# Two attention blocks with a mixture of 32 experts between them

A Trainium2 kernel in Tile, and a series of changes to it. Each change is traced through the code, then its result is given.

The kernel runs `block1`, then `moe`, then `block2`; most fp32 matmuls are made from `hi` and `lo` float32r parts with three products in `mm3`. In `moe` each expert gathers its token rows from `h1d` by indirect DMA, transposes them with `t128`, streams weights through `ws_get`, and, expert 31 apart, scatters results to `ybuf`. Tokens beyond an expert's 128 places are handled by `overflow`, a runtime `For_i` loop placed before expert `OE` = 26, which loads and splits its own weights. TensorE accumulates in the PSUM tags `mm`, `sc` and `tp`, ScalarE and VectorE evacuate and split, and pools with a fixed number of slots per tag recycle the buffers. Tile dependencies supply the semaphores, and each slot is recycled only when all accesses to its tile are done.

## The inputs

The reference program's inputs, by name, type and shape:

~~~text
x: float32 [1, 512, 1024]
ln_in_g: float32 [1024]
ln_in_b: float32 [1024]
w_in: float32 [1, 1024, 5120]
b_gate: float32 [1, 2048]
lambda_q1: float32 [1, 64]
lambda_k1: float32 [1, 64]
lambda_q2: float32 [1, 64]
lambda_k2: float32 [1, 64]
subln_w: float32 [1, 128]
rel_bias: float32 [1, 8, 257]
w_branch_a: float32 [1, 512, 1024]
w_branch_b: float32 [1, 512, 1024]
w_out: float32 [1, 1024, 1024]
ln1_g: float32 [1, 1024]
ln1_b: float32 [1, 1024]
w_router: float32 [1, 1024, 32]
b_router: float32 [1, 32]
w_exp_in: float32 [1, 32, 1024, 2048]
b_exp_in: float32 [1, 32, 2048]
w_exp_out: float32 [1, 32, 1024, 1024]
b_exp_out: float32 [1, 32, 1024]
ln2_g: float32 [1, 1024]
ln2_b: float32 [1, 1024]
w_in_2: float32 [1, 1024, 4114]
cmp_pos_2: float32 [1, 32, 64]
w_ck1_2: float32 [1, 2048, 128]
w_ck2_2: float32 [1, 128, 64]
w_cv1_2: float32 [1, 2048, 128]
w_cv2_2: float32 [1, 128, 64]
hg_lb_2: float32 [1, 384]
hg_norm_w_2: float32 [1, 384]
w_out_2: float32 [1, 1024, 1024]
ln_g_2: float32 [1, 1024]
ln_b_2: float32 [1, 1024]
rel_bias_2: float32 [32, 6]
~~~

## The kernel

This version passes the check below. Parts that the changes do not touch are left out, as marked.

~~~python
from contextlib import ExitStack
import numpy as np
import concourse.bacc as bacc
import concourse.bass as bass
import concourse.mybir as mybir
import concourse.tile as tile
from concourse._compat import with_exitstack
from concourse.bass_utils import run_bass_kernel_spmd
F32 = mybir.dt.float32
FR = mybir.dt.float32r
BF = mybir.dt.bfloat16
I32 = mybir.dt.int32
U32 = mybir.dt.uint32
AF = mybir.ActivationFunctionType
OP = mybir.AluOpType
AX = mybir.AxisListType
NEG = -1.0e30
ALPHA = 2.0 ** 0.25
NS, NH = 17, 10
LL = 4, 2
CE = 20
LP = 1
HF, SF = 104, 85
GX = 12
OL, OS, OL2, OS2, OE = 1, 1, 3, 1, 26
PK = (0, 2)
GMAX = 7.0 * (1.0 + float(np.tanh(7.0 * 0.851)))
def f(ap):
    return ap.bitcast(F32)
def mix_in(main, fill, nm, nf):
    i = j = 0
    for _ in main:
        i += 1
        while j * nm < i * nf:
            j += 1
            if next(fill, 1):
                break
    for _ in fill:
        pass
class K:
    def __init__(self, tc, ctx, a, out, dbg):
        self.tc, self.nc, self.a, self.out, self.dbg = tc, tc.nc, a, out, dbg
        E = ctx.enter_context
        self.const = E(tc.tile_pool(name="const", bufs=1))
        self.S = E(tc.tile_pool(name="S", bufs=NS))
        self.W = E(tc.tile_pool(name="W", bufs=2))
        self.P = E(tc.tile_pool(name="P", bufs=2, space=bass.MemoryType.PSUM))
        self.D = E(tc.tile_pool(name="D", bufs=1, space=bass.MemoryType.DRAM))
        self.n = 0
        self.ws_init()
    def uid(self, s):
        self.n += 1
        return f"{s}_{self.n}"
    def slot(self, shape, dt=FR, name="s"):
        small = int(np.prod(shape[1:])) <= 1024
        return self.S.tile(shape, dt, name=self.uid(name), tag="H" if small else "S", bufs=NH if small else NS)
    def ps(self, shape, tag, bufs):
        return self.P.tile(shape, F32, name=self.uid(tag), tag=tag, bufs=bufs)
    def mm(self, shape=(128, 512)):
        return self.ps(list(shape), "mm", 4)
    def tp(self, shape=(128, 4, 128)):
        return self.ps(list(shape), "tp", 2)
    def sc(self, shape=(128, 512)):
        return self.ps(list(shape), "sc", 2)
    def w(self, shape, dt, tag, bufs=2):
        return self.W.tile(shape, dt, name=self.uid(tag), tag=tag, bufs=bufs)
    def mm3(self, out, l, r, start, stop, **kw):
        (lh, ll), (rh, rl) = l, r
        mm = self.nc.tensor.matmul
        mm(out, lh, rh, start=start, stop=False, **kw)
        mm(out, lh, rl, start=False, stop=False, **kw)
        mm(out, ll, rh, start=False, stop=stop, **kw)
    def mm3s(self, ops, start, stop):
        for x, y in ((0, 0), (0, 1), (1, 0)):
            for out, l, r in ops:
                self.nc.tensor.matmul(out, l[x], r[y], start=start and x == y, stop=stop and x == 1)
    def split(self, src, hi, lo, scale=1.0):
        nc = self.nc
        nc.scalar.activation(hi, src, AF.Copy, scale=scale)
        if scale == 1.0:
            nc.vector.tensor_tensor(lo, src, f(hi), op=OP.subtract)
        else:
            nc.vector.scalar_tensor_tensor(lo, src, scale, f(hi), op0=OP.mult, op1=OP.subtract)
    def ws_init(self):
        self.plan, self.raws, self.ready = [], [], []
        self.ws_ld = self.ws_sp = self.ws_used = 0
        self.look_l, self.look_s = 2, 1
        self.ws_cap = 1 << 30
    def ws_add(self, shape, *pieces):
        self.plan.append((shape, pieces))
    def ws_cols(self, w, c0, n):
        w3 = w.rearrange("(k p) c -> p k c", p=128)[:, :, c0:c0 + n]
        self.ws_add([128, w3.shape[1], n], (lambda r: r, w3))
# ... lines 94 to 111 left out
    def ws_get(self):
        i = self.ws_used
        self.ws_used += 1
        self.ws_pump(i + 1 + self.look_s + self.look_l, i + 1 + self.look_s)
        r = self.ready[i]
        self.ready[i] = None
        return r
    def gb(self, g, b):
        t = self.slot([128, 2, 1024], F32, "gb")
        for i, n in enumerate((g, b)):
            ap = self.a[n]
            self.nc.sync.dma_start(t[:, i, :], bass.AP(tensor=ap.tensor, offset=ap.offset, ap=[[0, 128], [1, 1024]]))
        return t[:, 0, :], t[:, 1, :]
    def consts(self):
        nc, c = self.nc, self.const
        t = self.w([128, 512], I32, "s")
        nc.gpsimd.iota(t[:, :128], pattern=[[1, 128]], base=0, channel_multiplier=-1)
        self.ident = c.tile([128, 128], F32, name="ident")
        nc.vector.tensor_scalar(self.ident, t[:, :128], 0.0, None, op0=OP.is_equal)
        self.ones = c.tile([128, 128], F32, name="ones")
        nc.vector.memset(self.ones, 1.0)
        self.eps = c.tile([128, 1], F32, name="eps")
        nc.vector.memset(self.eps, 1e-5)
        self.mhalf = c.tile([128, 8], F32, name="mhalf")
        nc.vector.memset(self.mhalf, -0.5)
    def dists(self):
        nc = self.nc
        self.dist = self.slot([128, 512], F32, "dist")
        t2 = self.w([128, 512], I32, "s")
        nc.gpsimd.iota(t2, pattern=[[1, 512]], base=-384, channel_multiplier=-1)
        nc.scalar.activation(self.dist, t2, AF.Abs)
    def ln(self, x, g, b, out, pool=1):
# ... lines 144 to 153 left out
        for i in range(2):
# ... lines 155 to 157 left out
            (nc.gpsimd if i < pool else nc.vector).tensor_tensor(out[:, sl], out[:, sl], b[:, sl], op=OP.add)
    def transp(self, src, i, hi, lo):
        nc = self.nc
        for g in range(2):
            tp = self.tp()
            for k in range(4):
                nc.tensor.transpose(tp[:, k, :], src[:, (4 * g + k) * 128:(4 * g + k + 1) * 128], self.ident)
            self.split(tp, hi[g][:, :, i * 128:(i + 1) * 128], lo[g][:, :, i * 128:(i + 1) * 128])
    def block1(self):
# ... lines 167 to 177 left out
        def gate_cols(n):
            jj, t, x = n // 4, n // 2 % 2, n % 2
            self.ws_cols(w_in, 3072 + t * 1024 + jj * 256 + 128 * x, 128)
# ... lines 181 to 205 left out
        hd = self.D.tile([512, 1024], F32, name="hd")
# ... lines 207 to 214 left out
        def proj_t(ps, w, c):
            for k in range(8):
                self.mm3(ps, (w[0][:, k, c:c + 128], w[1][:, k, c:c + 128]), rt(k), k == 0, k == 7)
                yield
# ... lines 219 to 240 left out
        def scores(qk, i, biases):
            kl = (i + 1) * 128
            sc = [self.sc() for _ in range(2)]
            q = slice(i * 128, i * 128 + 128)
            ps = [slice(0, 64), slice(64, 128)]
            self.mm3s([(sc[s][:, :kl], (qk[p, 0, 0, q], qk[p, 0, 1, q]), (qk[p, 1, 0, :kl], qk[p, 1, 1, :kl]))
                       for s, p in enumerate(ps)], True, True)
            return [self.softmax_exp(sc[s], kl, biases[s][:, 512 - kl:]) for s in range(2)]
# ... lines 249 to 257 left out
            def finish(i, p0):
                self.pT(p0, i, aT)
                yield
                self.pv(o, i, lambda kt: vt[:, kt, vc], aT)
# ... lines 262 to 300 left out
            def finish(i, ps):
                for s, p0 in enumerate(ps):
                    self.pT(p0, i, aTs[s])
                yield
                for s in range(2):
                    self.pv(o[s], i, lambda kt: vt[:, kt, vc], aTs[s])
                    yield
# ... lines 308 to 325 left out
        def gate(n):
            jj, t, x = n // 4, n // 2 % 2, n % 2
            if n % 4 == 0:
                gts[jj] = self.slot([128, 2, 2, 512], F32, "gt")
            ps = self.mm()
            yield from proj_t(ps, self.ws_get(), 0)
            j = 8 * t + 2 * jj + x
            nc.scalar.activation(gts[jj][:, t, x, :], ps, AF.Tanh, scale=0.5, bias=hbg[:, j:j + 1])
# ... lines 334 to 354 left out
        def fill(u):
            if u < 7:
                yield from unit_proj(u + 1)
            for n in range(u, GX if u == 7 else u + 1):
                yield from gate(n)
# ... lines 360 to 374 left out
        sub = c.tile([128, 1], F32, name="sub")
        nc.scalar.dma_start(sub, a["subln_w"].rearrange("(p o) -> p o", o=1))
        bgate = c.tile([128, 16], F32, name="bgate")
        nc.scalar.dma_start(bgate, a["b_gate"])
        lamj = self.w([128, 512], F32, "s")[:, :64]
        lams = c.tile([128, 4], F32, name="lams")
# ... lines 381 to 384 left out
        nlam = c.tile([128, 1], F32, name="nlam")
        nc.vector.scalar_tensor_tensor(nlam, lams[:, 1:2], -0.2, lams[:, 0:1], op0=OP.add, op1=OP.subtract)
        nc.vector.tensor_scalar(sub, sub, 0.8, None, op0=OP.mult)
        hbg = c.tile([128, 16], F32, name="hbg")
        nc.vector.tensor_scalar(hbg, bgate, 0.5, None, op0=OP.mult)
        for u in range(8):
            if u == 2:
                rbd = self.D.tile([128, 8, 384], F32, name="rbd")
                nrb0 = c.tile([128, 8], F32, name="nrb0")
# ... lines 394 to 427 left out
        h1d = self.D.tile([512, 1024], F32, name="h1d")
        self.h1d = h1d
        def sink(i, h1):
            tk = slice(128 * i, 128 * i + 128)
            nc.scalar.dma_start(h1d[tk, :], h1)
            if self.dbg == "h1":
                nc.sync.dma_start(self.out[tk, :], h1)
            self.route(i, h1)
            nc.scalar.activation(self.acc[i // 2][:, i % 2, :], h1, AF.Copy, scale=ALPHA)
# ... lines 437 to 440 left out
        def w_in(e):
            for k in range(8):
                self.ws_add([128, 2048], (lambda r: r, a["w_exp_in"][e, k * 128:(k + 1) * 128, :]))
        def w_out(e):
            for k in range(4):
                self.ws_add([128, 2, 1024], (lambda r: r, a["w_exp_out"][e, k * 256:(k + 1) * 256, :]
                                             .rearrange("(k p) c -> p k c", p=128)))
# ... lines 448 to 454 left out
    def moe_consts(self):
# ... lines 456 to 458 left out
        self.br = c.tile([128, 32], F32, name="br")
        ap = a["b_router"]
        nc.scalar.dma_start(self.br, bass.AP(tensor=ap.tensor, offset=ap.offset, ap=[[0, 128], [1, 32]]))
        it = self.w([128, 512], I32, "s")
        nc.gpsimd.iota(it[:, :128], pattern=[[1, 128]], base=1, channel_multiplier=0)
        self.iota1 = c.tile([128, 128], F32, name="iota1")
        nc.vector.tensor_copy(self.iota1, it[:, :128])
        self.iota32 = c.tile([128, 32], F32, name="iota32")
        nc.vector.tensor_scalar(self.iota32, self.iota1[:, :32], -1.0, None, op0=OP.add)
        it = self.w([128, 512], I32, "s")
        nc.gpsimd.iota(it[:, :128], pattern=[[1, 128]], base=0, channel_multiplier=-1)
        self.tri = c.tile([128, 128], BF, name="tri")
        nc.vector.tensor_scalar(self.tri, it[:, :128], 0.0, None, op0=OP.is_gt)
        self.onesb = c.tile([128, 128], BF, name="onesb")
        nc.vector.memset(self.onesb, 1.0)
        self.pidx = c.tile([128, 1], F32, name="pidx")
        nc.vector.tensor_scalar(self.pidx, it[:, 0:1], -1.0, None, op0=OP.mult)
        self.pbig = c.tile([128, 1], F32, name="pbig")
        nc.vector.tensor_scalar(self.pbig, self.pidx, 65536.0, None, op0=OP.add)
        self.pidx1 = c.tile([128, 1], F32, name="pidx1")
        nc.vector.tensor_scalar(self.pidx1, self.pidx, 1.0, None, op0=OP.add)
        e64 = c.tile([64, 32], FR, name="e64")
        for i in range(2):
            sl = slice(32 * i, 32 * i + 32)
            nc.vector.tensor_copy(e64[sl, :], self.ident[sl, sl])
        self.e64 = e64
        self.selb = c.tile([128, 4, 32], BF, name="selb")
        self.posm = c.tile([128, 4, 32], F32, name="posm")
        self.V = c.tile([128, 4, 32, 4], BF, name="V")
# ... lines 488 to 490 left out
        self.gk = c.tile([128, 4, 4], F32, name="gk")
        self.gate_in = {}
        self.G = c.tile([128, 4, 32], F32, name="G")
        self.ybuf = self.D.tile([2048, 1024], F32, name="ybuf")
        self.identb = c.tile([128, 128], BF, name="identb")
        nc.vector.tensor_copy(self.identb, self.ident)
    def oh4(self, ixf):
        oh = self.w([128, 4, 32], F32, "oh4", 1)
        self.nc.vector.tensor_tensor(oh, self.iota32[:, None, :].to_broadcast([128, 4, 32]),
                                     ixf[:, :, None].to_broadcast([128, 4, 32]), op=OP.is_equal)
        return oh
    def route(self, i, h1):
# ... lines 503 to 515 left out
        nc.vector.max(out=mx, in_=lg)
        ix = self.w([128, 8], U32, "ix")
        nc.vector.max_index(out=ix, in_max=mx, in_values=lg)
        ixf = self.w([128, 4], F32, "ixf", 4)
        nc.vector.tensor_copy(ixf, ix[:, 0:4])
        oh = self.oh4(ixf)
        sel = self.w([128, 32], F32, "sel")
# ... lines 523 to 525 left out
        for j in range(i + 1):
            nc.tensor.matmul(pp[:, :32], self.tri if j == i else self.onesb, self.selb[:, j, :], start=j == 0, stop=j == i)
        nc.vector.scalar_tensor_tensor(self.posm[:, i, :], pp[:, :32], 1.0, sel, op0=OP.add, op1=OP.mult)
        cs = self.w([128, 32], F32, "cs")
# ... lines 530 to 533 left out
    def gates_of(self, i):
# ... lines 535 to 539 left out
        sm = self.w([128, 1], F32, "gsm")
        nc.scalar.activation(g4, mx[:, 0:4], AF.Exp, bias=nm, accum_out=sm)
        nc.vector.reciprocal(sm, sm)
        nc.vector.tensor_scalar(g4, g4, sm, None, op0=OP.mult)
# ... lines 544 to 555 left out
    def moe_bias(self):
        nc, a = self.nc, self.a
        raw = self.slot([64, 2048], F32, "braw")
        for i in range(2):
            nc.scalar.dma_start(raw[32 * i:32 * i + 32, :], a["b_exp_in"])
        self.bin = self.slot([64, 2048], FR, "bin")
        nc.scalar.activation(self.bin, raw, AF.Copy)
        nc.vector.tensor_tensor(raw[32:64, :], raw[32:64, :], f(self.bin[32:64, :]), op=OP.subtract)
        nc.scalar.activation(self.bin[32:64, :], raw[32:64, :], AF.Copy)
        self.bout = self.slot([32, 1024], F32, "bout")
        nc.scalar.dma_start(self.bout, a["b_exp_out"])
# ... lines 567 to 571 left out
    def acc_bias(self):
        nc = self.nc
        for i in range(4):
# ... lines 575 to 578 left out
            for n in range(2):
                pb = self.sc()
                nsl = slice(512 * n, 512 * n + 512)
                nc.tensor.matmul(pb, gT, self.bout[:, nsl], start=True, stop=True)
                av = self.acc[i // 2][:, i % 2, nsl]
                nc.vector.tensor_tensor(av, av, pb, op=OP.add)
    def onehot(self, e):
        oh = self.w([128, 4, 128], BF, "oh", 1)
        self.nc.vector.tensor_tensor(oh, self.iota1[:, None, :].to_broadcast([128, 4, 128]),
                                     self.posm[:, :, e:e + 1].to_broadcast([128, 4, 128]), op=OP.is_equal)
        return oh
    def moe_index(self, e):
        return self.slots_of(self.onehot(e), [self.V[:, i, e, :] for i in range(4)])
    def slots_of(self, oh, V):
        nc = self.nc
        ps = self.tp()
        for i in range(4):
            nc.tensor.matmul(ps[:, 0, :4], oh[:, i, :], V[i], start=i == 0, stop=i == 3)
        ixf = self.w([128, 2], F32, "sxf")
        nc.vector.tensor_reduce(out=ixf[:, 1:2], in_=ps[:, 0, 0:4], axis=AX.X, op=OP.add)
        nc.vector.tensor_reduce(out=ixf[:, 0:1], in_=ps[:, 0, 0:3], axis=AX.X, op=OP.add)
        ix = self.w([128, 2], I32, "sx", 6)
        nc.vector.tensor_scalar(ix, ixf, self.pbig, None, op0=OP.add)
        return ix.bitcast(U32)
    def moe_gather(self, e, ix):
        nc = self.nc
        xg = self.xg[e % 2]
        nc.gpsimd.indirect_dma_start(out=xg, out_offset=None, in_=self.h1d[:, :],
                                     in_offset=bass.IndirectOffsetOnAxis(ap=ix[:, 0:1], axis=0),
                                     bounds_check=511, oob_is_err=False)
        return xg
    def t128(self, src, scale=1.0):
        nc = self.nc
        xT = [self.slot([128, 8, 128], FR, "xT") for _ in range(2)]
        for g in range(2):
            tp = self.tp()
            for k in range(4):
                nc.tensor.transpose(tp[:, k, :], src[g][:, k * 128:(k + 1) * 128], self.ident)
            ks = slice(4 * g, 4 * g + 4)
            self.split(tp, xT[0][:, ks, :], xT[1][:, ks, :], scale)
        return xT
    def moe_h(self, xT, ones, brow, get):
        nc = self.nc
        hb = [self.mm() for _ in range(4)]
        for n in range(4):
            nc.tensor.matmul(hb[n], ones, brow[:, n * 512:(n + 1) * 512], start=True, stop=False)
        for k in range(8):
            wh, wl = get()
            for n in range(4):
                nsl = slice(n * 512, n * 512 + 512)
                self.mm3(hb[n], (xT[0][:, k, :], xT[1][:, k, :]), (wh[:, nsl], wl[:, nsl]), False, k == 7)
        return hb
    def swiglu(self, hb):
        nc = self.nc
        r = []
        for n in range(2):
            t = self.w([128, 512], F32, "s", 2)
            nc.scalar.activation(t, hb[n], AF.Tanh, scale=0.851)
            u = self.w([128, 512], F32, "p", 4)
            nc.scalar.activation(u, hb[2 + n], AF.Identity, bias=1.0)
            nc.vector.scalar_tensor_tensor(t, t, 1.0, hb[n], op0=OP.add, op1=OP.mult)
            nc.vector.tensor_scalar(u, u, 8.0, -6.0, op0=OP.min, op1=OP.max)
            nc.vector.scalar_tensor_tensor(u, t, GMAX, u, op0=OP.min, op1=OP.mult)
            r.append(u)
        return r
    def moe_y(self, aT, get):
        yb = [self.sc() for _ in range(2)]
        for k2 in range(4):
            wh, wl = get()
            for kk in range(2):
                k = 2 * k2 + kk
                for n in range(2):
                    nsl = slice(n * 512, n * 512 + 512)
                    self.mm3(yb[n], (aT[0][:, k, :], aT[1][:, k, :]), (wh[:, kk, nsl], wl[:, kk, nsl]), k == 0, k == 7)
        return yb
    def y_out(self, yb, ix):
        nc = self.nc
        y = self.slot([128, 1024], F32, "h4")
        for n in range(2):
            nc.scalar.copy(y[:, n * 512:n * 512 + 512], yb[n])
        self.moe_scatter(y, ix)
    def moe_scatter(self, y, ix):
        self.nc.gpsimd.indirect_dma_start(out=self.ybuf[:, :], out_offset=bass.IndirectOffsetOnAxis(ap=ix[:, 1:2], axis=0),
                                          in_=y, in_offset=None, bounds_check=2047, oob_is_err=False)
    def plane(self, k):
        r = []
        for i in range(4):
            yp = self.slot([128, 1024], F32, "yp")
            self.nc.gpsimd.dma_start(yp, self.ybuf[k * 512 + i * 128:k * 512 + i * 128 + 128, :])
            r.append(yp)
        return k, r
    def combine(self, k, yp):
        for i in range(4):
            av = self.acc[i // 2][:, i % 2, :]
            if k in PK:
                self.nc.scalar.activation(yp[i], yp[i], AF.Copy, scale=self.gk[:, i, k:k + 1])
                self.nc.gpsimd.tensor_tensor(av, av, yp[i], op=OP.add)
            else:
                self.nc.vector.scalar_tensor_tensor(av, yp[i], self.gk[:, i, k:k + 1], av, op0=OP.mult, op1=OP.add)
    def count(self):
        nc, c = self.nc, self.const
        pc = self.sc()
        for i in range(4):
            nc.tensor.matmul(pc[:, :32], self.onesb, self.selb[:, i, :], start=i == 0, stop=i == 3)
        self.xb = xb = c.tile([128, 32], F32, name="xb")
# ... lines 684 to 686 left out
        self.nx = c.tile([128, 2], F32, name="nx")
        nc.vector.tensor_reduce(out=self.nx[:, 0:1], in_=xb, axis=AX.X, op=OP.add)
        nxi = c.tile([128, 2], I32, name="nxi")
        nc.vector.tensor_copy(nxi[:, 0:1], self.nx[:, 0:1])
        self.nxi = nxi
    def overflow(self, free):
        nc, a = self.nc, self.a
        n = nc.values_load(self.nxi[0:1, 0:1], min_val=0, max_val=16)
        with self.tc.For_i(0, n, 1) as j:
# ... lines 696 to 702 left out
            nc.vector.tensor_tensor(le, le, self.xb, op=OP.mult)
            nc.vector.tensor_reduce(out=bf, in_=le, axis=AX.X, op=OP.add)
            nc.vector.tensor_tensor(bf, jf, bf, op=OP.subtract)
            nc.vector.tensor_scalar(bf, bf, 1.0, 128.0, op0=OP.add, op1=OP.mult)
            ei = self.w([128, 1], I32, "ovi", 1)
            nc.vector.tensor_copy(ei, ef)
            er = nc.sync.value_load(ei[0:1, 0:1], min_val=0, max_val=31)
            nc.vector.tensor_scalar(oe, self.iota32, ef, None, op0=OP.is_equal)
            pr = t[:, 128:256].rearrange("p (i e) -> p i e", i=4)
            pos = t[:, 4:8]
            oeb = oe[:, None, :].to_broadcast([128, 4, 32])
            nc.vector.tensor_tensor(pr, self.posm, oeb, op=OP.mult)
            nc.vector.tensor_reduce(out=pos, in_=pr, axis=AX.X, op=OP.add)
            nc.vector.tensor_scalar(pos, pos, bf, None, op0=OP.subtract)
            oh = self.w([128, 4, 128], BF, "oh", 1)
            nc.vector.tensor_tensor(oh, self.iota1[:, None, :].to_broadcast([128, 4, 128]),
                                    pos[:, :, None].to_broadcast([128, 4, 128]), op=OP.is_equal)
            V = self.w([128, 4, 4], BF, "ovV", 1)
            nc.vector.tensor_copy(V, self.V[:, :, 0, :])
            nc.vector.tensor_scalar(V[:, :, 0], pos, -1.0, self.pidx1, op0=OP.mult, op1=OP.add)
            nc.vector.tensor_tensor(pr, self.V[:, :, :, 3], oeb, op=OP.mult)
            nc.vector.tensor_reduce(out=t[:, 8:12], in_=pr, axis=AX.X, op=OP.add)
            nc.vector.tensor_copy(V[:, :, 3], t[:, 8:12])
            ix = self.slots_of(oh, [V[:, i, :] for i in range(4)])
            x = self.moe_gather(free, ix)
            xT = self.t128([x[:, :512], x[:, 512:]])
            nc.vector.tensor_scalar(ecol, self.pidx, 32.0, -32.0, op0=OP.is_ge, op1=OP.mult)
            nc.vector.tensor_tensor(ecol, ecol, self.pidx, op=OP.add)
            e64 = self.w([64, 2], FR, "ove", 1)
            nc.vector.tensor_scalar(e64[:, 0:1], ecol[:64, :], ef[:64, :], None, op0=OP.is_equal)
            raw, hi, lo = self.slot([128, 2048], F32, "oraw"), self.slot([128, 2048], FR, "ohi"), self.slot([128, 2048], FR, "olo")
            def get(w, k, shape):
                v = [x if len(shape) == 2 else x.rearrange("p (k c) -> p k c", k=2) for x in (raw, hi, lo)]
                nc.sync.dma_start(v[0], w)
                self.split(*v)
                return v[1:]
            w1 = a["w_exp_in"][bass.ds(er, 1)].rearrange("o (k p) c -> p (o k) c", p=128)
            w2 = a["w_exp_out"][bass.ds(er, 1)].rearrange("o (k p) c -> p (o k) c", p=128)
            it = iter(range(8))
            def get1():
                k = next(it)
                return get(w1[:, k, :], k, [128, 2048])
            it2 = iter(range(4))
            def get2():
                k = next(it2)
                return get(w2[:, 2 * k:2 * k + 2, :], k, [128, 2, 1024])
            hb = self.moe_h(xT, e64[:, 0:1].to_broadcast([64, 128]), self.bin, get1)
            aT = self.t128(self.swiglu(hb), 0.5)
            self.y_out(self.moe_y(aT, get2), ix)
    def moe(self):
        nc = self.nc
        self.look_l, self.look_s = LL
        self.ws_cap = self.moe_end
        self.ws_pump(self.ws_used + 5, self.ws_used + 1)
        ix, xg, xT = {}, {}, {}
        for e in range(2):
            ix[e] = self.moe_index(e)
            xg[e] = self.moe_gather(e, ix[e])
        x0 = xg.pop(0)
        xT[0] = self.t128([x0[:, :512], x0[:, 512:]])
        aT = None
        def y(e):
            self.y_out(self.moe_y(aT, self.ws_get), ix.pop(e))
        for e in range(32):
            if e == OE:
                self.overflow(e % 2)
            if e + 2 < 32:
                ix[e + 2] = self.moe_index(e + 2)
                xg[e + 2] = self.moe_gather(e + 2, ix[e + 2])
            if e == CE:
                self.block2_consts()
            if e == 1:
                for i in range(4):
                    self.gates_of(i)
                self.acc_bias()
                self.count()
            pl = {30: (0,), 31: (1,)}.get(e, ())
            if e == 31:
                oh = self.onehot(31)
                tp = self.tp()
                for i in range(4):
                    nc.tensor.matmul(tp[:, i, :], oh[:, i, :], self.identb, start=True, stop=True)
                ohT = self.slot([128, 512], FR, "ohT")
                nc.scalar.copy(ohT, tp.rearrange("p i t -> p (i t)"))
                y(30)
            pl = [self.plane(k) for k in pl]
            hb = self.moe_h(xT.pop(e), self.e64[:, e:e + 1].to_broadcast([64, 128]), self.bin, self.ws_get)
            for x in pl:
                self.combine(*x)
            r = self.swiglu(hb)
            if 0 < e < 31:
                y(e - 1)
            if e == 31:
                pl = [self.plane(k) for k in (2, 3)]
            aT = self.t128(r, 0.5)
            if e + 1 < 32:
                x1 = xg.pop(e + 1)
                xT[e + 1] = self.t128([x1[:, :512], x1[:, 512:]])
        self.ws_cap = self.moe_end + 2
        yb = self.moe_y(aT, self.ws_get)
        for x in pl:
            self.combine(*x)
        yt = self.slot([128, 2, 1024], FR, "yt")
        for n in range(2):
            nsl = slice(512 * n, 512 * n + 512)
            self.split(yb[n], yt[:, 0, nsl], yt[:, 1, nsl])
        def last(i):
            for n in range(2):
                nsl = slice(512 * n, 512 * n + 512)
                ps = self.mm()
                for x in range(2):
                    nc.tensor.matmul(ps, ohT[:, 128 * i:128 * i + 128], yt[:, x, nsl], start=x == 0, stop=x == 1)
                av = self.acc[i // 2][:, i % 2, nsl]
                nc.vector.scalar_tensor_tensor(av, ps, self.G[:, i, 31:32], av, op0=OP.mult, op1=OP.add)
        self.moe_last = last
    def softmax_exp(self, sc, kl, bias):
        nc = self.nc
        s = self.w([128, 512], F32, "s", 2)
        mn = self.w([128, 1], F32, "mn", 4)
        nc.vector.tensor_tensor_reduce(s[:, :kl], sc[:, :kl], bias, op0=OP.add, op1=OP.min, scale=1.0, scalar=3e38,
                                       accum_out=mn)
        p = self.w([128, 512], F32, "p", 4)
        sm = self.w([128, 1], F32, "sm", 6)
        nc.scalar.activation(p[:, :kl], s[:, :kl], AF.Exp, scale=-1.0, bias=mn, accum_out=sm)
        return p, sm
    def pT(self, p, i, aT):
        tp = self.tp()
        for kt in range(i + 1):
            self.nc.tensor.transpose(tp[:, kt, :], p[:, kt * 128:(kt + 1) * 128], self.ident)
        kl = 128 * i + 128
        self.nc.scalar.copy(aT[:, i, :kl], tp.rearrange("p k t -> p (k t)")[:, :kl])
    def pv(self, o, i, v, aT, start=True, stop=True):
        for kt in range(i + 1):
            self.nc.tensor.matmul(o[:, i * 128:(i + 1) * 128], v(kt), aT[:, i, kt * 128:(kt + 1) * 128],
                                  start=start and kt == 0, stop=stop and kt == i)
    def block2_plan(self):
        w, a = self.a["w_in_2"], self.a
        c0 = 0
        for n in [256] * 2 + [128] * 10 + [256, 128, 18] + [128] * 4 + ["w_ck1_2", "w_cv1_2"] + [128] * 11:
            if isinstance(n, str):
                for x in range(2):
                    self.ws_add([128, 8, 128], (lambda r: r, a[n][1024 * x:1024 * x + 1024].rearrange("(k p) c -> p k c", p=128)))
            else:
                self.ws_cols(w, c0, n)
                c0 += n
        for n in range(4):
            self.ws_cols(a["w_out_2"], n * 256, 256)
    def block2_consts(self):
# ... lines 851 to 853 left out
        self.tmask = c.tile([128, 6, 64], mybir.dt.uint8, name="tmask")
        nc.vector.tensor_copy(self.tmask.rearrange("p a b -> p (a b)"), cs[:, :384])
        self.triI = c.tile([128, 128], F32, name="triI")
        nc.vector.tensor_copy(self.triI, cs[:, 384:512])
        lb = c.tile([128, 6, 3], F32, name="lb")
        nc.scalar.dma_start(lb[:, 0, :], a["hg_lb_2"])
        self.hnw = c.tile([128, 3], F32, name="hnw")
# ... lines 861 to 871 left out
    def block2_bias(self):
# ... lines 873 to 878 left out
        self.t5d = self.D.tile([128, 6, 384], F32, name="t5d")
        self.t5f = c.tile([128, 6], F32, name="t5f")
        for h in range(6):
            ps = self.sc()
            nc.tensor.matmul(ps[:, :384], tb[:, h:h + 1].to_broadcast([32, 128]), t5, start=True, stop=True)
            v = vec[:, h % 4, :]
            nc.scalar.activation(v, ps[:, :384], AF.Copy, scale=-1.0)
# ... lines 886 to 899 left out
    def block2(self):
        nc, a = self.nc, self.a
        TT, TS, STT, ACT = nc.vector.tensor_tensor, nc.vector.tensor_scalar, nc.vector.scalar_tensor_tensor, nc.scalar.activation
        t2c = self.slot([128, 896], F32, "t2c")
        self.pmask, self.smask, self.sbig, self.m01 = t2c[:, :128], t2c[:, 128:256], t2c[:, 256:384], t2c[:, 384:]
        nc.sync.dma_start(t2c, a["cst"][:, 512:])
        xTh = [self.slot([128, 4, 512], FR, "xTh") for _ in range(2)]
        xTl = [self.slot([128, 4, 512], FR, "xTl") for _ in range(2)]
        x2d = self.D.tile([512, 1024], F32, name="x2d")
        g, b = self.gb("ln2_g", "ln2_b")
        rt = lambda k: (xTh[k // 4][:, k % 4, :], xTl[k // 4][:, k % 4, :])
        rtt = lambda k, i: (xTh[k // 4][:, k % 4, i * 128:(i + 1) * 128], xTl[k // 4][:, k % 4, i * 128:(i + 1) * 128])
        self.look_l, self.look_s = 1, 1
        self.ws_cap = len(self.plan)
        T = {}
        def hv_proj(i, w):
            ps = self.mm()
            for x in range(2):
                for k in range(8):
                    self.mm3(ps[:, 256 * x:256 * x + 256], rtt(k, i), (w[x][0][:, k, :], w[x][1][:, k, :]), k == 0, k == 7)
            nc.scalar.copy(T["hv"][:, i, :], ps)
        for i in range(4):
            self.moe_last(i)
        for i in range(4):
# ... lines 924 to 926 left out
            if self.dbg == "x2":
                nc.sync.dma_start(self.out[i * 128:(i + 1) * 128, :], x2)
            self.transp(x2, i, xTh, xTl)
            if i == 0:
# ... lines 931 to 937 left out
        def proj_t(n=128):
            w = self.ws_get()
            ps = self.mm()
            for k in range(8):
                self.mm3(ps[:n], (w[0][:, k, :], w[1][:, k, :]), rt(k), k == 0, k == 7)
                yield
            self.pj = ps
        def P_fq(j):
            T["hj", j] = self.slot([128, 4, 512], F32, "hj")
            yield from proj_t()
            nc.vector.tensor_copy(T["hj", j][:, 0, :], self.pj)
            yield from proj_t()
            nc.scalar.copy(T["hj", j][:, 1, :], self.pj)
# ... lines 951 to 989 left out
        def P_compress():
# ... lines 991 to 993 left out
            for t in range(2):
                yield from proj_t()
                Yr = self.slot([128, 16, 2, 32], F32, "Yr")
                Y = self.slot([128, 16, 2, 64], FR, "Y")
# ... lines 998 to 1048 left out
        def P_nq():
            nq = [self.slot([128, 2, 2, 512], FR, "nq") for j in range(2)]
            T["nq"] = [nq[j // 2][:, j % 2] for j in range(3)]
            for j in range(3):
                yield from proj_t()
                self.split(self.pj, T["nq"][j][:, 0, :], T["nq"][j][:, 1, :], scale=-0.125)
        def silu(dst):
            t = self.w([128, 512], F32, "s", 2)
            ACT(t, self.pj, AF.Tanh, scale=0.5)
            STT(dst, t, 1.0, self.pj, op0=OP.add, op1=OP.mult)
        mT = {}
        def mslot(j):
            q = j // 4
            if q not in mT:
                mT[q] = self.slot([128, 4, 512], FR, "mTh"), self.slot([128, 4, 512], FR, "mTl")
            return mT[q][0][:, j % 4, :], mT[q][1][:, j % 4, :]
        def P_zh():
            for j in range(3):
                yield from proj_t()
                z = self.slot([128, 512], F32, "z")
                silu(z)
                tp = self.tp()
                for c in range(4):
                    nc.tensor.transpose(tp[:, c, :], T["ho"][:, j, 128 * c:128 * c + 128], self.ident)
                t = self.w([128, 512], F32, "p", 4)
                STT(t, tp.rearrange("p c t -> p (c t)"), self.hnw[:, j:j + 1], z, op0=OP.mult, op1=OP.mult)
                self.split(t, *mslot(5 + j), scale=0.5)
        def P_z():
            z4, z1 = self.slot([128, 4, 512], F32, "z4"), self.slot([128, 512], F32, "z1")
            T["z"] = [z4[:, x, :] for x in range(4)] + [z1]
            for j in range(5):
                yield from proj_t()
                silu(T["z"][j])
        def mix(j, o):
            t = self.w([128, 512], F32, "p", 4)
            for s in range(2):
                hp = slice(64 * s, 64 * s + 64)
                TT(t[hp], T["z"][j][hp], o[s][hp], op=OP.mult)
            self.split(t, *mslot(j), scale=0.5)
        def hgrn():
            T["ho"] = self.slot([128, 3, 512], F32, "ho")
            lb = self.lb
            for j in range(3):
# ... lines 1092 to 1101 left out
                B = f_
# ... lines 1103 to 1126 left out
                for lv in range(6):
                    half = 2 << lv
                    L = S4[:, 2 + lv % 2, :]
# ... lines 1130 to 1132 left out
                    R = Bv[:, :, 0, half - 1:half].to_broadcast([128, 4 * nb, half])
# ... lines 1134 to 1151 left out
                QK = self.slot([128, 2, 512], F32, "hw")
# ... lines 1153 to 1159 left out
                D = self.w([128, 4], F32, "hD")
# ... lines 1161 to 1168 left out
                S = self.w([128, 128], F32, "hS", 2)
# ... lines 1170 to 1172 left out
                for c in range(4):
                    cs = slice(128 * c, 128 * c + 128)
                    if c < 3:
                        U = self.sc()
# ... lines 1177 to 1199 left out
        def stick():
            c0 = (0, 0, 384, 640)
            def pair():
                return self.slot([128, 2, 512], F32, "sa"), self.slot([128, 2, 768], F32, "sb")
            def at(p, kt, x=slice(None)):
                return p[kt > 0][:, x, c0[kt]:c0[kt] + 512 - 128 * kt]
            for j in range(2):
# ... lines 1207 to 1253 left out
        def nsa():
            pc = self.slot([128, 3, 4, 2, 32], F32, "pc")
            for j in range(3):
                ps = self.sc((128, 4, 64))
                for i in range(4):
                    q = slice(128 * i, 128 * i + 128)
                    self.mm3(ps[:, i, :], (T["nq"][j][:, 0, q], T["nq"][j][:, 1, q]), (T["kc"][:, 0, :], T["kc"][:, 1, :]),
                             True, True)
                TT(pc[:, j].rearrange("p i s n -> p i (s n)"), ps, self.biasc[:, j].rearrange("p i s n -> p i (s n)"), op=OP.add)
                yield
# ... lines 1264 to 1278 left out
            for j in range(3):
                biases = []
                for s in range(2):
                    h = 3 * s + j
                    bias = self.w([128, 512], F32, "bias", 3)
                    nc.gpsimd.tensor_copy(bias[:, 0:256], self.t5f[:, h:h + 1].to_broadcast([128, 256]))
                    d = self.t5d
                    nc.sync.dma_start(bias[:, 256:512], bass.AP(tensor=d.tensor, offset=d.offset + 384 * h + 127,
                                                                ap=[[6 * 384 - 1, 128], [1, 256]]))
                    biases.append(bias)
                tp = self.tp()
                for i in range(4):
# ... lines 1291 to 1295 left out
                for s in range(2):
                    nc.tensor.matmul(o[s], T["vc"], pcT, start=True, stop=False)
                aTs = [[self.slot([128, 4, 512], F32, "aT") for _ in range(2)] for _ in range(2)]
                def finish(i, br, ps):
                    for s, p0 in enumerate(ps):
                        self.pT(p0, i, aTs[br][s])
                    yield
                    for s in range(2):
                        self.pv(o[s], i, lambda kt: T["v"][:, br, kt, :], aTs[br][s], False, br == 1 and i == 3)
                        yield
                last = None
                for i in range(4):
                    kl = (i + 1) * 128
                    qs = slice(128 * i, 128 * i + 128)
                    for br in range(2):
                        sc = [self.sc() for _ in range(2)]
                        kk = T["k"]
                        self.mm3s([(sc[s][:, :kl], (T["nq"][j][hp, 0, qs], T["nq"][j][hp, 1, qs]),
                                    (kk[hp, br, 0, :kl], kk[hp, br, 1, :kl]))
                                   for s, hp in enumerate((slice(0, 64), slice(64, 128)))], True, True)
                        ps = []
                        for s in range(2):
# ... lines 1318 to 1329 left out
        def chain(*gs):
            for x in gs:
                yield from x
# ... lines 1333 to 1340 left out
        if self.dbg == "mixed":
            for k in range(8):
                t = self.w([128, 512], F32, "p", 4)
                TT(t, f(mT[k // 4][0][:, k % 4, :]), f(mT[k // 4][1][:, k % 4, :]), op=OP.add)
                nc.sync.dma_start(self.out[k * 128:(k + 1) * 128, :], t)
            return
        hs = [self.slot([128, 2, 1024], F32, "hr") for _ in range(2)]
        self.out_proj([mT[q][0] for q in range(2)], [mT[q][1] for q in range(2)], x2d, hs, "ln_g_2", "ln_b_2",
                      lambda i, y: nc.sync.dma_start(self.out[128 * i:128 * i + 128, :], y))
    def out_proj(self, mTh, mTl, res, hs, gn, bn, sink):
        nc = self.nc
        g, b = self.gb(gn, bn)
        for n2 in range(2):
# ... lines 1354 to 1356 left out
            for i in range(4):
                tk = slice(i * 128, i * 128 + 128)
                h = hs[i // 2][:, i % 2, :]
                if n2 == 0:
                    nc.scalar.dma_start(h, res[tk, :])
                ps = self.mm()
                for n in range(2):
                    for k in range(8):
                        self.mm3(ps[:, n * 256:n * 256 + 256], (mTh[k // 4][:, k % 4, tk], mTl[k // 4][:, k % 4, tk]),
                                 (wo[n][0][:, k, :], wo[n][1][:, k, :]), k == 0, k == 7)
                hn = h[:, n2 * 512:n2 * 512 + 512]
# ... lines 1368 to 1375 left out
@with_exitstack
def tile_kernel(ctx: ExitStack, tc: tile.TileContext, a, out, dbg=None):
    k = K(tc, ctx, a, out, dbg)
    k.block1()
    if dbg not in ("attn", "merged", "h1"):
        k.moe()
        k.block2()
# ... lines 1383 to 1394 left out
    def pair(c0):
        return [c0 + 64 * h + d for h in (0, 3, 1, 4, 2, 5) for d in range(64)]
    def span(c0, n):
        return list(range(c0, c0 + n))
# ... lines 1399 to 1403 left out
    r["w_out_2"] = r["w_out_2"][pair(0) + span(384, 640)]
    r["cmp_pos_2"] = r["cmp_pos_2"].reshape(16, 128).T
    r["hg_lb_2"] = r["hg_lb_2"].reshape(3, 128).T
    r["hg_norm_w_2"] = r["hg_norm_w_2"].reshape(3, 128).T
    r["cst"], r["t5"] = shape_constants()
    return {n: np.ascontiguousarray(v) for n, v in r.items()}
def shape_constants():
    p, t = np.arange(128)[:, None], np.arange(128)[None, :]
    m = []
    for lv in range(6):
        h = 2 << lv
        m.append(((p // (2 * h) == t // (2 * h)) & (p % (2 * h) < h))[:, np.arange(128) % (2 * h) >= h])
    m.append(p >= t)
    m.append((p // 2 == t // 2) & (p <= t))
    m.append(p < t)
    m.append(-NEG * (p >= t))
    m.append(np.broadcast_to(np.arange(512)[None, :] % 128 != 0, (128, 512)))
    cst = np.concatenate(m, axis=1).astype(np.float32)
    rel = 255 - np.arange(384)
    n = np.maximum(rel, 0)
    large = 16 + (np.log(np.maximum(n, 1).astype(np.float32) / 16) / np.float32(np.log(8.0)) * 16).astype(np.int32)
    bucket = np.where(n < 16, n, np.clip(large, 0, 31))
    t5 = ((np.arange(32)[:, None] == bucket[None, :]) & (rel >= 0)[None, :]).astype(np.float32)
    return cst, t5
def build(arrs, out_shape=(512, 1024), dbg=None):
    nc = bacc.Bacc("TRN2", target_bir_lowering=False, num_devices=1)
    aps = {}
    for n, v in arrs.items():
        aps[n] = nc.dram_tensor(f"in_{n}_dram", v.shape, mybir.dt.from_np(v.dtype), kind="ExternalInput").ap()
    o = nc.dram_tensor("out_0_dram", out_shape, F32, kind="ExternalOutput").ap()
    with tile.TileContext(nc) as tc:
        tile_kernel(tc, aps, o, dbg)
    return nc
def kernel(**inputs):
    arrs = lay_out(inputs)
    nc = build(arrs)
    r = run_bass_kernel_spmd(nc, [{f"in_{n}_dram": v for n, v in arrs.items()}], core_ids=[0])
    return r.results[0]["out_0_dram"].reshape(1, 512, 1024)
~~~

## The check

Each version is built for the chip and then run in the instruction-level simulator with its race detector on. The run must end, and the outputs must be finite and agree with the reference within bounds. A version can fail by a data race (a PSUM bank conflict among them), a semaphore race, a deadlock, NaN or inf, wrong values, a read of memory that it has not written, or a refusal by the build. The simulator fills memory that was never written with NaN and refuses most reads of bytes that still belong to an earlier tile. Tile gives a tile its slot at its first write; tiles of one tag take their slots in the order in which the code first writes them, while other ready work may be reordered; a deadlock over slots is found when the kernel is built.

## Change 1, to the kernel above

~~~diff
--- before.py
+++ after.py
@@ -622,11 +622,12 @@
         hb = [self.mm() for _ in range(4)]
         for n in range(4):
             nc.tensor.matmul(hb[n], ones, brow[:, n * 512:(n + 1) * 512], start=True, stop=False)
-        for k in range(8):
+        k = n = 0
+        while k < 8:
             wh, wl = get()
-            for n in range(4):
-                nsl = slice(n * 512, n * 512 + 512)
-                self.mm3(hb[n], (xT[0][:, k, :], xT[1][:, k, :]), (wh[:, nsl], wl[:, nsl]), False, k == 7)
+            for c in range(0, wh.shape[1], 512):
+                self.mm3(hb[n], (xT[0][:, k, :], xT[1][:, k, :]), (wh[:, c:c + 512], wl[:, c:c + 512]), False, k == 7)
+                k, n = k + n // 3, (n + 1) % 4
         return hb
     def swiglu(self, hb):
         nc = self.nc
@@ -643,13 +644,14 @@
         return r
     def moe_y(self, aT, get):
         yb = [self.sc() for _ in range(2)]
-        for k2 in range(4):
+        k = n = 0
+        while k < 8:
             wh, wl = get()
-            for kk in range(2):
-                k = 2 * k2 + kk
-                for n in range(2):
-                    nsl = slice(n * 512, n * 512 + 512)
-                    self.mm3(yb[n], (aT[0][:, k, :], aT[1][:, k, :]), (wh[:, kk, nsl], wl[:, kk, nsl]), k == 0, k == 7)
+            if len(wh.shape) == 3:
+                wh, wl = (x.rearrange("p k c -> p (k c)") for x in (wh, wl))
+            for c in range(0, wh.shape[1], 512):
+                self.mm3(yb[n], (aT[0][:, k, :], aT[1][:, k, :]), (wh[:, c:c + 512], wl[:, c:c + 512]), k == 0, k == 7)
+                k, n = k + n, 1 - n
         return yb
     def y_out(self, yb, ix):
         nc = self.nc
@@ -730,25 +732,17 @@
             nc.vector.tensor_tensor(ecol, ecol, self.pidx, op=OP.add)
             e64 = self.w([64, 2], FR, "ove", 1)
             nc.vector.tensor_scalar(e64[:, 0:1], ecol[:64, :], ef[:64, :], None, op0=OP.is_equal)
-            raw, hi, lo = self.slot([128, 2048], F32, "oraw"), self.slot([128, 2048], FR, "ohi"), self.slot([128, 2048], FR, "olo")
-            def get(w, k, shape):
-                v = [x if len(shape) == 2 else x.rearrange("p (k c) -> p k c", k=2) for x in (raw, hi, lo)]
-                nc.sync.dma_start(v[0], w)
-                self.split(*v)
-                return v[1:]
             w1 = a["w_exp_in"][bass.ds(er, 1)].rearrange("o (k p) c -> p (o k) c", p=128)
             w2 = a["w_exp_out"][bass.ds(er, 1)].rearrange("o (k p) c -> p (o k) c", p=128)
-            it = iter(range(8))
-            def get1():
-                k = next(it)
-                return get(w1[:, k, :], k, [128, 2048])
-            it2 = iter(range(4))
-            def get2():
-                k = next(it2)
-                return get(w2[:, 2 * k:2 * k + 2, :], k, [128, 2, 1024])
-            hb = self.moe_h(xT, e64[:, 0:1].to_broadcast([64, 128]), self.bin, get1)
+            it = iter([w[:, k, c:c + 512] for w in (w1, w2) for k in range(8) for c in range(0, w.shape[2], 512)])
+            def get():
+                raw, hi, lo = self.w([128, 512], F32, "bias", 3), self.w([128, 512], FR, "p", 4), self.w([128, 512], FR, "p", 4)
+                nc.sync.dma_start(raw, next(it))
+                self.split(raw, hi, lo)
+                return hi, lo
+            hb = self.moe_h(xT, e64[:, 0:1].to_broadcast([64, 128]), self.bin, get)
             aT = self.t128(self.swiglu(hb), 0.5)
-            self.y_out(self.moe_y(aT, get2), ix)
+            self.y_out(self.moe_y(aT, get), ix)
     def moe(self):
         nc = self.nc
         self.look_l, self.look_s = LL
~~~

The change makes `moe_h` and `moe_y` walk weight pieces in 512-column steps, and makes `overflow` stream 512-column pieces through the rotating `bias` and `p` tiles. Two things are to be checked: whether the `k`, `n` counters give every piece its own contraction block, PSUM tile and start and stop flags, and whether the four `p` slots serve `hi`, `lo` and `swiglu`'s `u` without a circular wait.

`k, n = k + n // 3, (n + 1) % 4` uses the old `n`, so `k` rises only after `n` = 3. A 2048-column `ws_get` piece makes four such steps; `overflow` lists 32 `w1` pieces, `k` outer and `c` inner, one step each. Every `hb[n]` is opened by its bias matmul and closed at `k == 7`. In `moe_y`, `k + n, 1 - n` makes two steps per `k`, matching flattened [128, 2, 1024] pieces and the 16 `w2` pieces. Each `yb[n]` starts once and stops once.

The body writes 64 `p` tiles in `moe_h`, two `u`, then 32 in `moe_y`. A pair is freed by its own `mm3`, which needs no later `p` tile. The first `u` needs `hb[2]`, finished by piece 30 of 0 to 31; that piece's two slots go to the two `u`.

The transposes in `t128` read `u` and need no `p` slot. The first `w2` pair takes piece 31's slots, and its `mm3` waits for `aT`, which among the `p` tiles needs only the two `u`. Expert 25's own `u` tiles are last read by the `t128` that precedes `overflow` in the code, so the block can start with all four `p` slots free. Every wait points at an earlier tile, so no circle forms.

Verdict: it passes the check.

Result: the version passed the check.

## Change 2, on top of change 1

~~~diff
--- before.py
+++ after.py
@@ -732,17 +732,25 @@
             nc.vector.tensor_tensor(ecol, ecol, self.pidx, op=OP.add)
             e64 = self.w([64, 2], FR, "ove", 1)
             nc.vector.tensor_scalar(e64[:, 0:1], ecol[:64, :], ef[:64, :], None, op0=OP.is_equal)
+            raw, hi, lo = self.slot([128, 1024], F32, "oraw"), self.slot([128, 1024], FR, "ohi"), self.slot([128, 1024], FR, "olo")
             w1 = a["w_exp_in"][bass.ds(er, 1)].rearrange("o (k p) c -> p (o k) c", p=128)
             w2 = a["w_exp_out"][bass.ds(er, 1)].rearrange("o (k p) c -> p (o k) c", p=128)
-            it = iter([w[:, k, c:c + 512] for w in (w1, w2) for k in range(8) for c in range(0, w.shape[2], 512)])
+            def pieces():
+                for k in range(8):
+                    for n in range(2):
+                        yield w1[:, k, n * 1024:n * 1024 + 1024]
+                for k in range(8):
+                    yield w2[:, k, :]
+            it = pieces()
             def get():
-                raw, hi, lo = self.w([128, 512], F32, "bias", 3), self.w([128, 512], FR, "p", 4), self.w([128, 512], FR, "p", 4)
                 nc.sync.dma_start(raw, next(it))
                 self.split(raw, hi, lo)
                 return hi, lo
+            def get2():
+                return [x[:, None, :] for x in get()]
             hb = self.moe_h(xT, e64[:, 0:1].to_broadcast([64, 128]), self.bin, get)
             aT = self.t128(self.swiglu(hb), 0.5)
-            self.y_out(self.moe_y(aT, get), ix)
+            self.y_out(self.moe_y(aT, get2), ix)
     def moe(self):
         nc = self.nc
         self.look_l, self.look_s = LL
~~~

The change replaces `overflow`'s rotating 512-column tiles with three reused 1024-column slots, and hands `moe_y` its pieces as three-dimensional views through `get2`. Two things are to be checked: whether the `NH` slots of tag `H` hold `oraw`, `ohi` and `olo` beside every tile live at `OE`, and whether the order of `pieces` matches the `k`, `n` order of `moe_h` and `moe_y`.

`slot` picks tag `H`, with `NH` = 10, when the free size is at most 1024, so `raw`, `hi` and `lo` all land there. The body's other printed `H` tiles are two `xT` from each of two `t128` calls and `h4` in `y_out`: eight in all. At `e == OE`, expert 25's `aT` pair awaits `y(25)`, and `xT[26]`, built at the end of iteration 25, awaits `moe_h`. That leaves 10 − 4 = 6.

The `For_i` block is one scheduling unit and starts only when the slots its body uses are free: at least eight against six. The four held tiles are released by expert 26's `moe_h` and by `y(25)`, both later in the code. Those write `mm` and `sc` tiles, and the block's own `moe_h` and `moe_y` must first-write those tags before them. The block waits for them and they wait for the block.

The order of `pieces` is sound: two 1024-column `w1` pieces cover `n` = 0 to 3 for each `k`, and each `w2` view flattens to two steps. The build deadlocks over `H`.

Verdict: it deadlocks.

Result: the version deadlocked.

~~~text
DeadlockException: Deadlock detected!
Tile hS_2996_15406 (needed by I-15407, InstMemset from kernel.py::1172) is waiting for a slot of tag 'hS' of pool 'W' (bufs=2); all of that tag's slots are held by hS_2906_14727, hS_2951_15042.
Tile ovf_2408_11853 (needed by I-11841, BassTileLoopBlock from kernel.py::697) is waiting for a slot of tag 'H' of pool 'S' (bufs=10); only 4 of that tag's slots are held (by xT_2400_11795, xT_2401_11796, xT_2404_11811, xT_2405_11812), but this control-flow block can't start until as many are free as its body uses.
[cut]
~~~

## Change 3, to the kernel above

~~~diff
--- before.py
+++ after.py
@@ -622,11 +622,12 @@
         hb = [self.mm() for _ in range(4)]
         for n in range(4):
             nc.tensor.matmul(hb[n], ones, brow[:, n * 512:(n + 1) * 512], start=True, stop=False)
-        for k in range(8):
+        k = n = 0
+        while k < 8:
             wh, wl = get()
-            for n in range(4):
-                nsl = slice(n * 512, n * 512 + 512)
-                self.mm3(hb[n], (xT[0][:, k, :], xT[1][:, k, :]), (wh[:, nsl], wl[:, nsl]), False, k == 7)
+            for c in range(0, wh.shape[1], 512):
+                self.mm3(hb[n], (xT[0][:, k, :], xT[1][:, k, :]), (wh[:, c:c + 512], wl[:, c:c + 512]), False, k == 7)
+                k, n = k + n // 3, (n + 1) % 4
         return hb
     def swiglu(self, hb):
         nc = self.nc
@@ -643,13 +644,14 @@
         return r
     def moe_y(self, aT, get):
         yb = [self.sc() for _ in range(2)]
-        for k2 in range(4):
+        k = 0
+        while k < 8:
             wh, wl = get()
-            for kk in range(2):
-                k = 2 * k2 + kk
+            for kk in range(wh.shape[1]):
                 for n in range(2):
                     nsl = slice(n * 512, n * 512 + 512)
                     self.mm3(yb[n], (aT[0][:, k, :], aT[1][:, k, :]), (wh[:, kk, nsl], wl[:, kk, nsl]), k == 0, k == 7)
+                k += 1
         return yb
     def y_out(self, yb, ix):
         nc = self.nc
~~~

The change makes `moe_h` walk each weight piece in 512-column steps, and makes `moe_y` take the number of row blocks per piece from `wh.shape[1]`. Two things are to be checked: whether `moe_h`'s `k`, `n` updates send each step to the right `hb[n]` with stop only at the last `k`, and whether `wh.shape[1]` in `moe_y` counts row blocks for pieces from both `ws_get` and `get2`.

`w_in` plans pieces of [128, 2048], and `get1` returns `hi` and `lo` unreshaped at [128, 2048], so `range(0, wh.shape[1], 512)` gives four steps per piece. `k, n = k + n // 3, (n + 1) % 4` reads the old `n`: steps 0, 1 and 2 leave `k` alone, and step 3 raises it and returns `n` to 0. Column offset `c` is then always 512·`n`. Eight pieces are taken, as `iter(range(8))` supplies. Each `hb[n]` is opened by its bias matmul, so start stays False, and stop is True only in its one step with `k` = 7.

`w_out` plans pieces of [128, 2, 1024], and `get2` reshapes 2048 columns with "p (k c) -> p k c" and `k=2`, so dimension 1 is 2 in both cases and `kk` counts row blocks of 128. `k += 1` stands after the loop over `n`, so both halves of a row block use one `k`.

Four pieces of two blocks bring `k` to 8, which matches `iter(range(4))`. Each `yb[n]` starts at `k` = 0 and stops at `k` = 7, once each.

Verdict: it passes the check.

Result: the version passed the check.

## Change 4, on top of change 1

~~~diff
--- before.py
+++ after.py
@@ -732,11 +732,17 @@
             nc.vector.tensor_tensor(ecol, ecol, self.pidx, op=OP.add)
             e64 = self.w([64, 2], FR, "ove", 1)
             nc.vector.tensor_scalar(e64[:, 0:1], ecol[:64, :], ef[:64, :], None, op0=OP.is_equal)
+            raw, hi, lo = self.slot([128, 1024], F32, "oraw"), self.slot([128, 1024], FR, "ohi"), self.slot([128, 1024], FR, "olo")
             w1 = a["w_exp_in"][bass.ds(er, 1)].rearrange("o (k p) c -> p (o k) c", p=128)
             w2 = a["w_exp_out"][bass.ds(er, 1)].rearrange("o (k p) c -> p (o k) c", p=128)
-            it = iter([w[:, k, c:c + 512] for w in (w1, w2) for k in range(8) for c in range(0, w.shape[2], 512)])
+            def pieces():
+                for k in range(8):
+                    for n in range(2):
+                        yield w1[:, k, n * 1024:n * 1024 + 1024]
+                for k in range(8):
+                    yield w2[:, k, :]
+            it = pieces()
             def get():
-                raw, hi, lo = self.w([128, 512], F32, "bias", 3), self.w([128, 512], FR, "p", 4), self.w([128, 512], FR, "p", 4)
                 nc.sync.dma_start(raw, next(it))
                 self.split(raw, hi, lo)
                 return hi, lo
~~~

The change replaces `overflow`'s rotating 512-column tiles with three reused 1024-column slots, and passes two-dimensional 1024-column pieces to both `moe_h` and `moe_y`. Two things are to be checked: whether the order of `pieces` matches the `k`, `n` order in which `moe_h` and `moe_y` consume columns, and whether the `NH` slots of tag `H` hold `oraw`, `ohi` and `olo` beside every tile live at `OE`.

`pieces` yields `w1[:, k, n * 1024:n * 1024 + 1024]` for two `n` per `k`. `moe_h` cuts each into two steps, so its own `n` runs 0, 1 and then 2, 3 before `k` rises: 16 pieces. Each `w2[:, k, :]` gives `moe_y` the steps `n` = 0 and 1 of one `k`: eight pieces, already two-dimensional. The order agrees.

`raw`, `hi` and `lo` have a free size of 1024, which `slot` places in tag `H` with `NH` = 10. The same loop body writes two `xT` tiles in each of its two `t128` calls and one `h4` in `y_out`, so its printed lines use eight. When `overflow` is reached at `e` = 26, the `aT` pair of expert 25 and the pair `xT[26]` are still unread, leaving six.

The `For_i` block is scheduled as a unit and cannot start with six free when its body uses at least eight. The held pairs are freed by `y(25)` and expert 26's `moe_h`, which need `sc` and `mm` tiles that come after the block's own in code order. Each side waits for the other, so the build deadlocks.

Verdict: it deadlocks.

Result: the version deadlocked.

~~~text
DeadlockException: Deadlock detected!
Tile hS_2996_15406 (needed by I-15407, InstMemset from kernel.py::1170) is waiting for a slot of tag 'hS' of pool 'W' (bufs=2); all of that tag's slots are held by hS_2906_14727, hS_2951_15042.
Tile ovf_2408_11853 (needed by I-11841, BassTileLoopBlock from kernel.py::697) is waiting for a slot of tag 'H' of pool 'S' (bufs=10); only 4 of that tag's slots are held (by xT_2400_11795, xT_2401_11796, xT_2404_11811, xT_2405_11812), but this control-flow block can't start until as many are free as its body uses.
[cut]
~~~
